# Encoder layer with attention, pooling and a gated feed-forward by seven-product matmuls

A Trainium2 kernel in Tile, and a series of changes to it. Each change is traced through the code, then its result is given.

The kernel splits the operands of its large matmuls into a rounded high part and a low remainder, and forms most of the products with `w_o`, `w_up` and `w_down` as seven block products each. In the up projection, TensorE writes the products to PSUM, and ScalarE and VectorE gather them into `z` tiles, apply `taps` and the gate, and DMAs on the gpsimd queue store the result in the DRAM tiles `gd` and `gd_last`. In the down projection, `factors()` yields a left factor from `gd` and a right factor from `w_down` or `wd_sum` for each chunk `c`, column half `cc` and product `i` but the first four, and `keep_product` accumulates the products in `sums`. `right_tile` rotates its tags through two slots of `pr` and, once `later` is filled, the extra slots of `p4` by `turns`, and `in_turn` chains the weight loads of chunks 0 and 1 on the sync queue. The scheduler creates all semaphores and gives a tile its slot at its first write, once an earlier holder has had its last access.

## The inputs

The reference program's inputs, by name, type and shape:

~~~text
x: float32 [1, 512, 2048]
pre_mix_g: float32 [1, 2048]
w_in: float32 [1, 2048, 4096]
rel_bias: float32 [1, 8, 257]
pool_w: float32 [1, 4, 256, 256]
pool_scale: float32 [1, 1024]
w_o: float32 [1, 2048, 2048]
post_mix_g: float32 [1, 2048]
pre_ffn_g: float32 [1, 2048]
w_up: float32 [1, 2048, 11264]
conv_w: float32 [1, 3, 11264]
conv_b: float32 [1, 11264]
w_down: float32 [1, 5632, 2048]
post_ffn_g: float32 [1, 2048]
~~~

## The kernel

This version passes the check below. Parts that the changes do not touch are left out, as marked.

~~~python
import math
from contextlib import ExitStack
import concourse.bass as bass
import concourse.tile as tile
from concourse import mybir
from concourse._compat import with_exitstack
from concourse.masks import make_identity
F32 = mybir.dt.float32
F32R = mybir.dt.float32r
AF = mybir.ActivationFunctionType
ALU = mybir.AluOpType
AX = mybir.AxisListType
P = 128
S = 512
D = 2048
NT = S // P
KD = D // P
CHUNK = 64
HEADS = 8
DH = 128
ATTN = HEADS * DH
WINDOWS = (2, 4, 8, 16)
F = 5632
KF = F // P
EPS = 1e-6
WARM = 9
NU = KF // 2
EARLY = 5
PAIRED = EARLY - 1
CU = 4
AHEAD = 3
T = S // 2
SCALE = 1.0 / math.sqrt(DH)
PAD = 16
V_PREMIX = 0
V_POSTMIX = V_PREMIX + KD
V_PREFFN = V_POSTMIX + KD
V_PSCALE = V_PREFFN + KD
V_CONV = V_PSCALE + 8
V_ALL = V_CONV + 4 * 2 * KF
def f32(ap):
    return ap.bitcast(F32)
def rows(w, r0, c0, a, b):
    return w[r0:r0 + a * P, c0:c0 + b].rearrange("(a p) c -> p a c", p=P)
class Weights:
    def __init__(self, specs, load, ahead):
        self.specs, self.load, self.ahead, self.tiles, self.used = specs, load, ahead, [], 0
    def prefetch(self, n=None):
        upto = min(len(self.specs), self.used + (self.ahead if n is None else n))
        while len(self.tiles) < upto:
            self.tiles.append(self.load(*self.specs[len(self.tiles)]))
    def get(self, name, ahead=None):
        assert self.specs[self.used][0] == name, (self.specs[self.used][0], name)
        self.used += 1
        self.prefetch(0)
        self.prefetch(ahead)
        tile_, self.tiles[self.used - 1] = self.tiles[self.used - 1], None
        return tile_
@with_exitstack
def encoder_layer(ctx: ExitStack, tc: tile.TileContext, x, xT, vecs, rel, post_mix, post_ffn,
# ... lines 61 to 63 left out
    const = ctx.enter_context(tc.tile_pool(name="const", bufs=1))
    phase = ctx.enter_context(ExitStack())
    big = phase.enter_context(tc.tile_pool(name="big", bufs=1))
    mixing = ctx.enter_context(ExitStack())
    acc = mixing.enter_context(tc.tile_pool(name="acc", bufs=1))
    psum = ctx.enter_context(tc.tile_pool(name="psum", bufs=1, space=bass.MemoryType.PSUM))
    singles = ctx.enter_context(ExitStack())
    def upper(name, stack):
        return stack.enter_context(tc.tile_pool(name=name, bufs=1, space=bass.MemoryType.PSUM, reuse_waits="tile"))
    upper_pool = upper("psb", singles)
    dram = ctx.enter_context(tc.tile_pool(name="dram", bufs=1, space=bass.MemoryType.DRAM))
    cycle = list(range(8))
    def bank(name, at=None):
        if at is None:
            at = cycle.pop(0)
            cycle.append(at)
        pool = psum if at < 2 else upper_pool
        return pool.tile([P, 512], F32, tag=f"ps{at}", bufs=1, name=name)
    def acc8(name, which, dt=F32):
        return acc.tile([P, 2048], dt, tag="acc" + which, bufs=2, name=name)
    def raw4(name):
        return big.tile([P, 1024], F32, tag="raw", bufs=6, name=name)
    def w4(name):
        return big.tile([P, 1024], F32R, tag="w4", bufs=8, name=name)
    vec = const.tile([P, V_ALL], F32, name="vec")
    nc.sync.dma_start(vec[:, :V_CONV], vecs[:, :V_CONV])
    ident = const.tile([P, P], F32, name="ident")
    make_identity(nc, ident)
    ones = const.tile([P, 1], F32, name="ones")
    nc.vector.memset(ones, 1.0)
    early = const.tile([P, P], F32, name="early")
    nc.vector.memset(early, 0.0)
    table = const.tile([P, 1], F32, name="table")
    nc.scalar.activation(table, ones, AF.Copy)
    mhalf = const.tile([P, NT], F32, name="mhalf")
# ... lines 99 to 102 left out
    def col(v, i):
        return vec[:, v + i:v + i + 1]
    def split(hi, lo, src, scale=None):
        if scale is None:
            rounded = nc.scalar.activation(hi, src, AF.Copy)
            split.low = nc.vector.tensor_sub(lo, src, f32(hi)).ins
        else:
            rounded = nc.scalar.activation(hi, src, AF.Copy, scale=scale)
            nc.vector.scalar_tensor_tensor(lo, src, scale, f32(hi), op0=ALU.mult, op1=ALU.subtract)
        split.last = rounded.ins
        return rounded.ins
    def load_w(name, src, a, b, ring=w4):
        n = a * b
        raw, hi, lo = raw4(name + "r"), ring(name + "h"), ring(name + "l")
        load_w.last = nc.sync.dma_start(raw[:, :n].rearrange("p (a b) -> p a b", a=a), src).ins
        split(hi[:, :n], lo[:, :n], raw[:, :n])
        return tuple(v[:, :n].rearrange("p (a b) -> p a b", a=a) for v in (hi, lo))
    def mm3(ps, l, r, first, last):
        nc.tensor.matmul(ps, l[0], r[0], start=first, stop=False)
        nc.tensor.matmul(ps, l[0], r[1], start=False, stop=False)
        nc.tensor.matmul(ps, l[1], r[0], start=False, stop=last)
    def whole(name):
        return big.tile([P, 8 * S], F32R, tag="hT", bufs=4, name=name)
    def hT4(name, shape):
        return whole(name).rearrange("p (s a b) -> p s a b", s=2, a=shape)
    def factor8(v, a):
        return v.rearrange("p (a s b) -> p s a b", s=2, a=a)
    def blk(hT, kb, sl=slice(None)):
        return tuple(hT[kb // 4][:, part, kb % 4, sl] for part in range(2))
    def part(w, *idx):
        return tuple(v[(slice(None),) + idx] for v in w)
    def token_sums(ps, squares):
        for t in range(NT):
            nc.tensor.matmul(ps[:, t:t + 1], squares[:, t * P:(t + 1) * P], ones, start=True, stop=True)
    def rstd(r, ssq):
        nc.vector.tensor_scalar(r, ssq, 1.0 / D, EPS, op0=ALU.mult, op1=ALU.add)
        wo_sums.mark = nc.gpsimd.tensor_tensor(r, r, mhalf[:, :r.shape[-1]], op=ALU.pow).ins
    def spread(ps, r):
        for t in range(NT):
            nc.tensor.transpose(ps[:, t * P:(t + 1) * P], r[:, t:t + 1].to_broadcast([P, P]), ident)
    def halves(name, w, c0, a, b):
        n = KD // a
        return [(f"{name}_{i}", rows(w, i * a * P, c0, a, b), a, b) for i in range(n)]
    def head_cols(what, h):
        return {"q": 0, "k": ATTN, "u": 3 * ATTN}[what] + h * P
    def qk_specs(h):
        return halves(f"q{h}", w_in, head_cols("q", h), 8, P), halves(f"k{h}", w_in, head_cols("k", h), 8, P)
    def v_specs(i):
        return halves(f"v{i}", w_in, 2 * ATTN + i * 512, 2, 512)
    def pm_spec(g):
        return [(f"pm{g}", pool_w[g].rearrange("(a p) c -> p a c", p=P), 2, 256)]
# ... lines 154 to 164 left out
    def wo_quarter(m, kh):
        return w_o[kh * ATTN:(kh + 1) * ATTN, m * ATTN:(m + 1) * ATTN]
    wo_sum = {i: dram.tile([ATTN, ATTN], F32, name=f"wo_sum{i}") for i in (5, 7, 6, 3)}
    wo_factor = {1: wo_quarter(0, 0), 2: wo_quarter(0, 1), 4: wo_quarter(1, 1), **wo_sum}
    WO_ORDER = 1, 2, 6, 7, 4, 5, 3
# ... lines 170 to 173 left out
    def wo_sums():
        def piece(src, r):
            return src[r * 256:(r + 1) * 256, :]
        steps = [(5, wo_quarter(1, 1), 0), (7, wo_quarter(0, 0), 0), (5, wo_quarter(1, 0), 1), (7, wo_quarter(1, 0), 1),
# ... lines 178 to 189 left out
    R = const.tile([P, S], F32, name="R")
    rt = const.tile([P, NT], F32, name="rt")
    const.tile([P, 40], F32, name="place")
# ... lines 193 to 219 left out
    def mix(kb):
        return mixT[kb // 4][:, kb % 4, :]
    with tc.tile_pool(name="p1", bufs=2, reuse_waits="tile") as p1:
        def t512(tag, dt=F32, bufs=2):
            return p1.tile([P, S], dt, tag=tag, bufs=bufs, name=tag)
# ... lines 225 to 234 left out
        recip = p1.tile([P, len(WINDOWS), PAD], F32, name="recip", bufs=1)
# ... lines 236 to 239 left out
        pth = p1.tile([P, 1408], F32R, tag="pth", bufs=1, name="pth")
        ptl = p1.tile([P, 1408], F32R, tag="ptl", bufs=1, name="ptl")
        PT_AT, PT_Q = (0, 512, 896, 1152), (0, P, 2 * P, 2 * P)
# ... lines 243 to 264 left out
        def head(what, h):
            keep(what, h, project(f"{what}{h}"))
# ... lines 267 to 279 left out
        def v_keep(i, ps):
            vh, vl = (acc8(f"v{p}{i}", "B", F32R).rearrange("p (a b) -> p a b", a=NT) for p in "hl")
            for t in range(NT):
                split(vh[:, t, :], vl[:, t, :], ps[t], rt[:, t:t + 1])
            state["v"] = vh, vl
        def load_bias(h):
            state["bias", h] = t512("bias", bufs=1)
            nc.sync.dma_start(state["bias", h], rel[h])
        def scores(h):
# ... lines 289 to 295 left out
            for t in range(NT):
# ... lines 297 to 301 left out
                nm = p1.tile([P, 1], F32, tag="st", bufs=16, name="nm")
                nc.vector.tensor_reduce(nm, s[:, :n], axis=AX.X, op=ALU.max, negate=True)
                sm = p1.tile([P, 1], F32, tag="st", bufs=16, name="sm")
                nc.scalar.activation(s[:, :n], s[:, :n], AF.Exp, bias=nm, accum_out=sm)
                rs = p1.tile([P, 1], F32, tag="st", bufs=16, name="rs")
# ... lines 307 to 329 left out
        def pool_proj(g, j):
            pool_keep(g, j, project(f"u{2 * g + j}"))
        def pool_keep(g, j, ps):
            w = WINDOWS[g]
            u = p1.tile([P, PAD + S], F32, tag="u", bufs=2, name="u")
# ... lines 335 to 337 left out
            while step < w:
                nxt = p1.tile([P, PAD + S], F32, tag="us", bufs=2, name="us")
# ... lines 340 to 343 left out
            edge = p1.tile([P, PAD], F32, tag="uf", bufs=2, name="uf")
# ... lines 345 to 361 left out
        def keep_mix(kb, ps, scale):
            nc.scalar.activation(mix(kb), ps, AF.Copy, scale=scale)
# ... lines 364 to 367 left out
        def spread1():
            spread(psr, rt)
            nc.vector.tensor_copy(R, psr)
# ... lines 371 to 397 left out
        def quarter(k, t, k0, n):
            kb = 8 * k + k0
            return mixT[kb // 4][:, kb % 4:kb % 4 + n, t * T:(t + 1) * T]
        first_h = [t512("s", F32R, bufs=4) for _ in range(4)]
        first_l = [z[:, a * S:(a + 1) * S] for z in (pth, ptl) for a in range(2)]
        def first_factor(kb, tb):
            at = kb % 2 * T + tb * P
            return tuple(v[kb // 2][:, at:at + P] for v in (first_h, first_l))
        for g in range(4):
            hi, lo = (v[g].rearrange("p (a b) -> p a b", a=2) for v in (first_h, first_l))
            split(hi, lo, quarter(0, 0, 2 * g, 2))
        def difference(k0, n):
            b11, b12 = quarter(0, 0, k0, n), quarter(0, 1, k0, n)
            nc.vector.tensor_sub(b11, b11, b12)
        GROUPS = (0, 4), (4, 2), (6, 2)
# ... lines 413 to 423 left out
        def eight(name, v=None):
            v = factor8(whole(name) if v is None else v, 8)
            return [v[:, :, :4, :], v[:, :, 4:, :]]
        wo_f = {i: eight(f"mf{i}") for i in (2, 6, 5, 3)}
        def put(f, k0, n, v):
            hi, lo = (f[k0 // 4][:, half, k0 % 4:k0 % 4 + n, :] for half in range(2))
            split(hi, lo, v)
        def mf(i, k0, n, v):
            put(wo_f[i], k0, n, v)
        def at(f, kb, sl=slice(None)):
            return tuple(f[kb // 4][:, half, kb % 4, sl] for half in range(2))
        def second(k0, n):
            mf(2, k0, n, quarter(1, 0, k0, n))
# ... lines 437 to 470 left out
        def new_banks(name, at):
            return {(cc, t): bank(f"{name}{cc}{t}", at + 2 * cc + t) for cc in range(2) for t in range(2)}
        X = new_banks("mx", 0)
# ... lines 474 to 481 left out
    NC = (NU - 2) // CU
    H, C = S // 2, D // 2
    gd = [[dram.tile([P, CU, 2, H], F32, name=f"gd{c}_{i}") for i in range(2)] for c in range(NC)]
    gd_last = [dram.tile([P, 2, S], F32, name=f"gd{u}") for u in (NU - 2, NU - 1)]
    sums = {n: dram.tile([2 * P, C], F32, name=f"sum{n}") for n in ("11", "16", "53", "74", "57")}
    ctx.enter_context(tc.tile_pool(name="edge", bufs=1, side="right")).tile([P, 56], F32, name="edge")
    pr = ctx.enter_context(tc.tile_pool(name="pr", bufs=2, side="right", reuse_waits="tile"))
    ps_ = phase.enter_context(tc.tile_pool(name="side", bufs=1, side="right", reuse_waits="tile"))
    later, turns = {}, {}
    def side(name):
        return ps_.tile([P, S], F32, tag="side", bufs=1, name=name)
    def right_tile(tag, name, dt=F32R):
        n = turns[tag] = turns.get(tag, -1) + 1
        if later and n % (2 + LATER[tag]) >= 2:
            return later[tag](name, dt)
        return pr.tile([P, CU, S], dt, tag=tag, bufs=2, name=name)
    LATER = {"raw1": 1, "wh": 2, "wl": 1}
    def raw1(name, dt=F32):
        return right_tile("raw1", name, dt)
    def in_turn(dest, src):
        with tc.issue_after(in_turn.last):
            in_turn.last = nc.sync.dma_start(dest, src).ins
        return in_turn.last
    in_turn.last = load_w.last
    def w_block(j, l, c=0, cs=slice(0, C)):
        r = 256 * CU * c
        return w_down[r:r + 256 * CU, l * C + cs.start:l * C + cs.stop].rearrange(
            "(u j p) n -> p u j n", j=2, p=P)[:, :, j, :]
    wd_sum = {i: dram.tile([P, CU, S], F32, name=f"wd_sum{i}") for i in (5, 7, 6, 4)}
    def wd_sums():
        def block(j, l):
            return w_block(j, l, 0, slice(0, S))
        for n, src, add in ((5, block(0, 0), 0), (7, block(0, 1), 0), (5, block(0, 1), 1), (7, block(1, 1), 1),
                            (6, wd_sum[5], 0), (6, block(1, 1), 1), (4, wd_sum[6], 0), (4, block(1, 0), 1)):
            for u in range(0, CU, 2):
                if add:
                    with tc.issue_after(factors.last_add):
                        nc.gpsimd.dma_start(wd_sum[n][:, u:u + 2, :], src[:, u:u + 2, :], accum_op=ALU.add)
                else:
                    with tc.issue_after(factors.last_load):
                        nc.sync.dma_start(wd_sum[n][:, u:u + 2, :], src[:, u:u + 2, :])
                yield
    def right(c, cc):
        cs = slice(cc * S, (cc + 1) * S)
        def load(j, l, ring=None):
            b = (ring or (later["raw2"] if j else raw1))(f"b{j}{l}")
            (nc.sync.dma_start if c > 1 else in_turn)(b, w_block(j, l, c, cs))
            return b
        def first_chunk(i):
            if i in ahead:
                return ahead.pop(i)
            if i in (1, 2):
                return load(i - 1, 0, raw1)
            b = later["raw1" if i in (7, 3) else "raw2"](f"b{i}")
            in_turn(b, w_block(1, 1, c, cs) if i == 3 else wd_sum[i])
            return b
        b = {}
        order = yield
        while True:
            i = order
            if i < 0:
                if c or cc:
                    b[{1: 11, 2: 21}[-i]] = load(-i - 1, 0, raw1)
                else:
                    ahead[-i] = first_chunk(-i)
                order = yield
                continue
            if c == cc == 0:
                v = first_chunk(i)
            else:
                for jl in {1: (11, 12)[:1 + (c > 0)], 5: (11, 12), 7: (22,), 6: (22,), 3: (22,), 2: (21,), 4: (21,)}[i]:
                    if jl not in b:
                        b[jl] = load(jl // 10 - 1, jl % 10 - 1, later["raw1"] if (c, cc, jl) == (0, 1, 12) else None)
                for n, into, other in ((5, 11, 12), (7, 12, 22), (6, 11, 22), (4, 21, 11)):
                    if i == n:
                        nc.vector.tensor_add(b[into], b[into], b[other])
                v = b[{1: 11, 5: 11, 7: 12, 6: 11, 2: 21, 3: 22, 4: 21}[i]]
            if not later and len(firsts) < 2:
                pair = whole("b").rearrange("p (s u n) -> p s u n", s=2, u=CU)
                hi, lo = pair[:, 0], pair[:, 1]
            else:
                hi, lo = right_tile("wh", "bh"), right_tile("wl", "bl")
            split(hi, lo, v)
            order = yield hi, lo
    ORDER, LAST_ORDER = (1, 5, 7, 6, 2, 3, 4), (1, 2, 5, 7, 6, 3, 4)
    def order_of(c, cc):
        return LAST_ORDER if (c, cc) == (NC - 1, 1) else ORDER
    ORDER0 = ((0, 1), (0, 2), (1, 1), (1, 2), *((cc, i) for cc in range(2) for i in (5, 7, 6, 3, 4)))
    DEST = {1: "16", 5: "57", 7: "57", 6: "16", 2: "11", 3: "53", 4: "74"}
    ADDED = {2: 1, 3: 5, 4: 7}
    kept, begun, ahead = {}, set(), {}
    def multiply(l, r):
        ps = [bank(f"p{t}") for t in range(2)]
        for u in range(CU):
            for t in range(2):
                mm3(ps[t], part(l, u, slice(t * P, (t + 1) * P)), part(r, u), u == 0, u == CU - 1)
        return ps
    def keep_product(c, cc, i, ps):
        if i in ADDED:
            v = u = kept.pop((cc, ADDED[i]))
            if i == 2 and (not c or order_of(c, cc) is LAST_ORDER):
                v = later["part"]("part")
            for t in range(2):
                nc.vector.tensor_add(v[:, t, :], ps[t], u[:, t, :])
        else:
            v = later["part"]("part")
            for t in range(2):
                nc.scalar.activation(v[:, t, :], ps[t], AF.Copy)
            kept[cc, i] = v
        n = DEST[i]
        dest = sums[n][:, cc * S:(cc + 1) * S].rearrange("(t p) n -> p t n", p=P)
        if (n, cc) in begun:
            nc.gpsimd.dma_start(dest, v, accum_op=ALU.add)
        else:
            nc.gpsimd.dma_start(dest, v)
            begun.add((n, cc))
    x2d = [dram.tile([P, D], F32, name=f"x2d{t}") for t in range(2, NT)]
    def hold(tag, name, dt=F32R):
        return pr.tile([P, CU, S], dt, tag=tag, bufs=2, name=name)
    def hold_factor(tag, name):
        return [factor8(hold(tag, f"{name}{i}").rearrange("p a b -> p (a b)"), 4) for i in range(2)]
    def hold_rows(tag, name):
        return [hold(tag, f"{name}{i}", F32).rearrange("p a b -> p (a b)") for i in range(2)]
    class Factors:
        AHEAD, LOOK = 4, 6
        def __init__(self):
# ... lines 608 to 625 left out
            self.homes = []
        def block(self, k, m, kh):
            return w_up[k // 2, k % 2, m, kh]
        def source(self, k, i):
# ... lines 630 to 638 left out
        LOADS = {"x": (1, 1), "w": (1, 1), "y": (0, 0), "z": (0, 1), "v": (1, 0), "u": (0, 1)}
        def ahead(self, k, v):
            self.raw[k, "x"] = v
            nc.sync.dma_start(v, self.block(k, 1, 1))
            self.add(k, "x", 1, 0)
        def load(self, k, i):
            what = "u" if i == 3 and k in (1, 2, 3, 4) else self.source(k, i)
            if (k, what) in self.raw:
                return True
            in_x = what == "x" and k >= 2 or what == "w" and k == self.last
            held, n = (self.held["x"], 3) if in_x else (self.held["r"], 6)
            if len(held) >= n and held[-n] in self.raw:
                return False
            if in_x and p3 is None:
                return False
            held.append((k, what))
            v = raw_x("wx") if in_x else raw4("w" + what)
            self.last_load = in_turn(v, self.block(k, *self.LOADS[what]))
            self.raw[k, what] = v
            if what == "x" and k in self.alone:
                self.add(k, "x", 1, 0)
            if what == "v":
                self.add(k, "v", 0, 0)
            return True
        def add(self, k, what, m, kh):
            self.last_add = nc.gpsimd.dma_start(self.raw[k, what], self.block(k, m, kh), accum_op=ALU.add).ins
        def make(self, k, i):
# ... lines 666 to 683 left out
            self.made.append(tuple(v.rearrange("p (a b) -> p a b", a=8) for v in (hi, lo)))
        def prefetch(self, n):
            upto = self.used + n + max(0, 2 - self.used)
            while n > 0 and len(self.made) < min(len(self.order), upto):
                self.look(upto + self.LOOK)
                self.make(*self.order[len(self.made)])
            if n > 0:
                self.look(upto + self.LOOK)
        def begin(self, homes):
            self.homes = homes
            while self.homes:
                self.look(len(self.made) + 1)
                self.make(*self.order[len(self.made)])
        def look(self, upto):
            while self.loaded < min(len(self.order), upto) and self.load(*self.order[self.loaded]):
                self.loaded += 1
        def get(self, n=AHEAD):
            self.used += 1
            self.prefetch(0)
            self.prefetch(n)
            v, self.made[self.used - 1] = self.made[self.used - 1], None
            return v
    def flat(v):
        return v.rearrange("p a b -> p (a b)")
# ... lines 708 to 710 left out
    def raw_x(name):
        return p3.tile([P, 1024], F32, tag="x", bufs=3, name=name)
    HOMES = {(0, "12"): 4, (1, "12"): 5, (2, "12"): 6, (3, "12"): 7, (4, "12"): 1,
# ... lines 714 to 716 left out
    def half_bank(k, i):
        tag = {5: "57", 7: "57", 1: "12", 2: "12", 6: "6", 3: "34", 4: "34"}[i]
        if (k, i) == (3, 6):
            return banks[2, "6"][0], slice(T, S)
        if (k, tag) not in banks:
            banks[k, tag] = bank(f"q{tag}_{k}", HOMES[k, tag]),
        return banks[k, tag][0], slice(T, S) if i in (7, 2, 4) else slice(0, T)
    def pair_bank(k, i):
        tag = "57" if i in (5, 7) else "34"
        if (k, tag) not in banks:
            n = 2 if tag == "57" else k % 2
            banks[k, tag] = pairs.tile([P, 2, S], F32, tag=f"pair{n}", bufs=1, name=f"q{tag}_{k}")
        return banks[k, tag][:, int(i in (7, 4)), :]
    def begin_z(k):
        z = zs[k] = flat(new_z())
        q12 = banks.pop((k, "12"))[0]
        nc.scalar.activation(z[:, 3 * T:], q12[:, :T], AF.Copy)
        nc.vector.tensor_add(z[:, :T], q12[:, T:], z[:, 3 * T:])
    def begin_one(k):
        z, q1 = flat(new_z()), banks.pop((k, "1"))
        zs[k] = z
        begin_one.copied = nc.scalar.activation(z[:, 3 * T:], q1[:, :T], AF.Copy).ins
        begin_one.added = nc.vector.tensor_add(z[:, 3 * T:], q1[:, T:], z[:, 3 * T:]).ins
    def begin_two(k):
        z, q2 = zs[k], banks.pop((k, "2"))
        nc.vector.tensor_add(z[:, :T], q2[:, :T], z[:, 3 * T:])
        nc.vector.tensor_add(z[:, :T], q2[:, T:], z[:, :T])
    def keep_pair(k):
        q57 = banks.pop((k, "57"))
        t57[k] = v = side("t57").rearrange("p (a b) -> p a b", a=2)
        copied = nc.scalar.activation(v, q57[:, :, :T], AF.Copy).ins
        return copied, nc.vector.tensor_add(v, q57[:, :, T:], v).ins
    def finish_six(k):
        z, q6, t = zs[k], banks.pop((k, "6")), t57.pop(k)
        v2 = z[:, 3 * T:]
        for half in range(2):
            nc.vector.tensor_add(v2, q6[:, half * T:(half + 1) * T], v2)
        nc.vector.tensor_add(z[:, T:3 * T].rearrange("p (a b) -> p a b", a=2), t,
                             v2[:, None, :].to_broadcast([P, 2, T]))
        nc.vector.tensor_add(v2, t[:, 0, :], z[:, 2 * T:3 * T])
    def done_bank(k, tag):
        return banks.pop((k, tag))[0]
    def begin_first():
        a, b = zs[0] = R, side("z0")
        q12 = done_bank(0, "12")
        nc.scalar.activation(b[:, T:], q12[:, :T], AF.Copy)
        nc.vector.tensor_add(a[:, :T], q12[:, T:], b[:, T:])
    def keep_first():
# ... lines 765 to 768 left out
        nc.vector.tensor_add(b[:, :T], q57[:, T:], b[:, T:])
        return nc.vector.tensor_add(b[:, T:], q57[:, :T], b[:, :T]).ins
    def keep_six(k):
        if k not in zs:
            begin_z(k)
        z = zs[k]
        if k == 3:
            q6 = done_bank(2, "6")[:, T:]
        elif k == 2:
            q6 = banks[2, "6"][0]
        else:
            q6 = done_bank(k, "6")
        q57, v2 = done_bank(k, "57"), z[:, 3 * T:]
        nc.vector.tensor_add(v2, q6[:, :T], v2)
        nc.vector.tensor_add(z[:, T:3 * T].rearrange("p (a b) -> p a b", a=2),
                             q57.rearrange("p (a b) -> p a b", a=2),
                             v2[:, None, :].to_broadcast([P, 2, T]))
        nc.vector.tensor_add(v2, q57[:, :T], z[:, 2 * T:3 * T])
    def both(f, kb):
        return f[kb // 4][:, :, kb % 4, :]
    def seven(k, i):
        w = factors.get(Factors.AHEAD - {(PAIRED, 7): 1, (EARLY, 1): 2, (end - 1, 5): 1, (end - 1, 7): 2}.get((k, i), 0))
        if k < PAIRED or k == PAIRED and i < 3:
            ps, half = half_bank(k, i)
            for kb in range(8):
                mm3(ps[:, half], part(w, kb), at(h_f[i], kb), kb == 0, kb == 7)
            return
        if i in (1, 2, 6):
            ps = banks[k, str(i)] = bank(f"q{i}_{k}", int(i == 2))
        else:
            ps = pair_bank(k, i)
        def wide(kb):
            nc.tensor.matmul(ps.rearrange("p (a b) -> p a b", a=2), w[0][:, kb], both(h_f[i], kb),
                             start=kb == 0, stop=kb == 7)
        for kb in range(7):
            wide(kb)
        for kb in range(8):
            nc.tensor.matmul(ps[:, :T], w[1][:, kb], at(h_f[i], kb)[0], start=False, stop=False)
        wide(7)
    m = [None] * NT
    for i, tag in ((7, "wl"), (4, "wh")):
        wo_f[i] = hold_factor(tag, f"mf{i}")
    pp, gain = hold_rows("raw1", "pp")
    nc.sync.dma_start(gain, post_mix[None, :].to_broadcast([P, D]))
    for group in GROUPS:
        mf(7, *group, quarter(0, 1, *group))
    for group in GROUPS:
        mf(4, *group, quarter(1, 0, *group))
    with tc.tile_pool(name="p2", bufs=1, reuse_waits="tile") as p2:
        ssq = p2.tile([P, NT, 4], F32, name="ssq")
        ssq2 = p2.tile([P, NT, 2], F32, name="ssq2")
        rms = [[p2.tile([P, 1], F32, name=f"r{n}{t}") for t in range(NT)] for n in "mx"]
        def square(t, n, v):
            nc.scalar.activation(side("junk"), v, AF.Square, accum_out=ssq[:, t, n:n + 1])
        def first_half(cc):
            return slice(cc * S, (cc + 1) * S)
        def second_half(cc):
            return slice((2 + cc) * S, (3 + cc) * S)
        def weigh(t, n, v, out):
            if n < 2:
                nc.vector.tensor_mul(out, v, gain[:, n * S:(n + 1) * S])
            else:
                nc.vector.scalar_tensor_tensor(out, v, -1.0, gain[:, n * S:(n + 1) * S], op0=ALU.mult, op1=ALU.mult)
# ... lines 832 to 857 left out
        def rstd2(r, parts):
            nc.vector.reduce_sum(r, parts, axis=AX.X)
            rstd(r, r)
        def load_x(t):
            xs = hold_rows("wl", f"x{t}")
            for j in range(2):
                nc.sync.dma_start(xs[j], x[(2 * t + j) * P:(2 * t + j + 1) * P, :])
            return xs
# ... lines 866 to 901 left out
        for n, first_bank in ((2, 4), (6, 0), (7, 4), (4, 0)):
            B = new_banks(f"m{n}", first_bank)
# ... lines 904 to 916 left out
        for n in (5, 3):
            B = new_banks(f"m{n}", 4 if n == 5 else 0)
# ... lines 919 to 927 left out
                    def after(t):
                        mixed(3, 1, t, ps[t])
                        xn.append(norm(1, t, xs, "AA"))
# ... lines 931 to 944 left out
        h0 = h0[-1]
        for i, tag in ((7, "wl"), (6, "wh"), (4, "raw1")):
            h_f[i] = hold_factor(tag, f"h{i}")
        def pieces(op):
            return [op(*(h[k][:, k0:k0 + 4, :] for k in range(2) for h in (h0, h1))) for k0 in (0, 4)]
        def combine(i, op):
            for k0, v in zip((0, 4), pieces(op)):
                put(h_f[i], k0, 4, v)
        def minus(a, b, out):
            nc.vector.tensor_sub(out, a, b)
            return out
        def minus_sum(a, b, out):
            nc.vector.scalar_tensor_tensor(out, a, -1.0, b, op0=ALU.mult, op1=ALU.subtract)
            return out
        rest = iter(factors.order[2 * EARLY:])
        combine(5, lambda b11, b12, b21, b22: minus(b11, b12, b11))
        combine(7, lambda b11, b12, b21, b22: minus(b22, b12, b12))
        seven(*next(rest))
        combine(6, lambda b11, b12, b21, b22: minus_sum(b11, b22, b11))
        with tc.issue_after(split.low):
            pieces(lambda b11, b12, b21, b22: minus_sum(b11, b21, b21))
        seven(*next(rest))
        combine(3, lambda b11, b12, b21, b22: b22)
        seven(*next(rest))
        seven(*next(rest))
        with tc.issue_after(keep_first()):
            combine(4, lambda b11, b12, b21, b22: b21)
    mixing.close()
    p3 = phase.enter_context(tc.tile_pool(name="p3", bufs=2, reuse_waits="tile"))
    def taps(z, b, c):
        v = [col(V_CONV, 4 * b + i) for i in range(4)]
        nc.scalar.activation(c, z, AF.Identity, scale=v[2], bias=v[3])
        nc.vector.scalar_tensor_tensor(c[:, 1:], z[:, :S - 1], v[1], c[:, 1:], op0=ALU.mult, op1=ALU.add)
        nc.vector.scalar_tensor_tensor(c[:, 2:], z[:, :S - 2], v[0], c[:, 2:], op0=ALU.mult, op1=ALU.add)
    def new_z():
        return p3.tile([P, 2, S], F32, tag="z", name="z")
    def gate(u, z):
        a = p3.tile([P, 2, S], F32, tag="ca", name="ca")
        for j in range(2):
            taps(z[j], 2 * u + j, a[:, j, :])
        nc.scalar.activation(flat(a), flat(a), AF.Gelu_apprx_tanh)
        return a
    def product(u, g, z):
        for j in range(2):
            c = p3.tile([P, S], F32, tag="cb", name="cb")
            taps(z[j], KF + 2 * u + j, c)
            nc.vector.tensor_mul(g[:, j, :], g[:, j, :], c)
        if u < NC * CU:
            for i in range(2):
                nc.gpsimd.dma_start(gd[u // CU][i][:, u % CU, :, :], g[:, :, i * H:(i + 1) * H])
        else:
            nc.gpsimd.dma_start(gd_last[u - NC * CU], g)
    def rows_of(z):
        return z if isinstance(z, tuple) else (z[:, :S], z[:, S:])
    def keep_all(k):
        z = zs.pop(k)
        if k == 0:
            q34 = done_bank(k, "34")
            for v, half in ((z[0][:, T:], slice(0, T)), (z[1][:, :T], slice(T, S))):
                nc.vector.tensor_add(v, q34[:, half], v)
        elif k < PAIRED:
            nc.vector.tensor_add(z[:, T:3 * T], done_bank(k, "34"), z[:, T:3 * T])
        else:
            q34, v = banks.pop((k, "34")), z[:, T:3 * T].rearrange("p (a b) -> p a b", a=2)
            for half in range(2):
                nc.vector.tensor_add(v, q34[:, :, half * T:(half + 1) * T], v)
# ... lines 1011 to 1024 left out
    def first_left():
        def load(i, j):
            v = raw4(f"a{i}{j}").rearrange("p (u n) -> p u n", u=CU)
            in_turn(v, gd[0][i][:, :, j, :])
            return v
        def parts(v):
            hi, lo = (w4(f"a{p}").rearrange("p (u n) -> p u n", u=CU) for p in "hl")
            split(hi, lo, v)
            return hi, lo
        for j in range(2):
            yield parts(load(0, j))
    for _ in range(2):
        new_z()
    for _ in range(2):
        p3.tile([P, 2, S], F32, tag="ca", name="ca")
# ... lines 1040 to 1042 left out
    for r in rights:
        next(r)
    def next_first():
        cc, i = ORDER0[len(firsts)]
        r = rights[cc].send(i)
        firsts.append((cc, i, firsts[i - 1][2] if cc else next(lefts), r))
    up_banks, done = ctx.enter_context(ExitStack()), {}
    summing = wd_sums()
    for k, i in rest:
        if k == PAIRED and pairs is None:
            singles.close()
            pairs = up_banks.enter_context(
                tc.tile_pool(name="pairs", bufs=1, space=bass.MemoryType.PSUM, reuse_waits="tile"))
            for n in (1, 2, 0):
                pairs.tile([P, 2, S], F32, tag=f"pair{n}", bufs=1, name="place")
        seven(k, i)
        if k > PAIRED and i == 1:
            begin_one(k)
            if k == EARLY:
                with tc.issue_after(begin_one.copied), tc.issue_after(begin_one.added):
                    factors.prefetch(Factors.AHEAD - 1)
        if k > PAIRED and i == 2:
            begin_two(k)
        done.setdefault(k, set()).add(i)
        if i == 1 and k > EARLY:
            next(summing, None)
        if k >= PAIRED and i in (5, 7) and {5, 7} <= done[k]:
            copied, added = keep_pair(k)
            if k == end - 1:
                with tc.issue_after(copied), tc.issue_after(added):
                    factors.prefetch(Factors.AHEAD)
        if (k, i) == (end, 7):
            finish_six(k)
            next_first()
        if (k, i) == (end, 4):
            for n in (1, 2):
                rights[0].send(-n)
        if (k, i) in ((end, 2), (end - 1, 3)):
            with tc.issue_after(split.last), tc.issue_after(split.low):
                next_first()
        if (k, i) == (end - 1, 3):
            for n in (1, 2):
                rights[1].send(-n)
        if (k, i) == (2, 6):
            continue
        if i == 6:
            if k == 3:
                keep_six(2)
            if k < PAIRED:
                keep_six(k)
            elif k < end:
                finish_six(k)
            if k == 1:
                begin_z(2)
        if i == (4 if k < 2 else 3):
            keep_all(k)
        if (k, i) == (end, 3):
            next_first()
            if k == 1:
                begin_z(3)
# ... lines 1103 to 1106 left out
    cycle[:] = 6, 7, 0, 1, 4, 5, 2, 3
    firsts = [(cc, i, multiply(l, r)) for cc, i, l, r in firsts]
    phase.close()
    with tc.tile_pool(name="p4", bufs=2, reuse_waits="tile") as p4:
        def ring(tag, shape, n):
            return lambda name, dt=F32: p4.tile([P, *shape], dt, tag=tag, bufs=n, name=name)
        raw2 = later["raw2"] = ring("raw2", (CU, S), 2)
        half_g = ring("g", (CU, 2, H), 2)
        slot_h, slot_l = ring("ah", (CU, H), 8), ring("al", (CU, H), 8)
        scratch = ring("scratch", (CU, H), 1)
        product_part = later["part"] = ring("part", (2, S), 5)
        for tag, n in LATER.items():
            later[tag] = ring(tag, (CU, S), n)
        for r in (later["wh"], raw2, half_g, later["raw1"], product_part, later["wl"], slot_h, slot_l, scratch):
            r("place")
        def left(c):
            def load(i):
                g = half_g(f"gc{i}")
                (nc.sync.dma_start if c > 1 else in_turn)(g, gd[c][i])
                return [g[:, :, j, :] for j in range(2)]
            if c > 1:
                i = yield
            (a11, a12), (a21, a22), s = load(0), load(1), scratch("s")
            v, state = {1: a11, 2: a12, 3: a12, 5: s, 7: a21, 6: s, 4: a22}, None
            if c < 2:
                i = yield
            while True:
                if i in (5, 7) and state is None:
                    nc.vector.tensor_sub(s, a22, a21)
                    state = "n1"
                if i == 5 and state == "s2" or i == 6:
                    nc.vector.scalar_tensor_tensor(s, s, -1.0, a11, op0=ALU.mult, op1=ALU.subtract)
                    state = "n1" if i == 5 else "s2"
                if i == 7:
                    nc.vector.tensor_sub(a21, a11, a21)
                if i == 3:
                    nc.vector.scalar_tensor_tensor(a12, a12, -1.0, s, op0=ALU.mult, op1=ALU.subtract)
                hi, lo = slot_h("ah", F32R), slot_l("al", F32R)
                split(hi, lo, v[i])
                i = yield hi, lo
        def factors():
            nonlocal right_split
            for c in range(NC):
                ls, made = left(c), {}
                rs = rights
                if c:
                    rs = [right(c, cc) for cc in range(2)]
                    for r in rs:
                        next(r)
                if c == 1:
                    turns["raw1"] += 1
                    rs[0].send(-1)
                elif not c:
                    for n in (5, 7, 6):
                        rs[0].send(-n)
                next(ls)
                for cc, i in [(cc, i) for cc in range(2) for i in order_of(c, cc)] if c else ORDER0[4:]:
                    r = rs[cc].send(i)
                    right_split = split.last
                    if i not in made:
                        made[i] = ls.send(i)
                    yield c, cc, i, made[i], r
        ready, right_split = [], None
        def next_product():
            c, cc, i, l, r = ready.pop(0)
            keep_product(c, cc, i, multiply(l, r))
        def keep_first_of(n):
            for _ in range(n):
                with tc.issue_after(right_split or split.last), tc.issue_after(split.last), tc.issue_after(split.low):
                    keep_product(0, *firsts.pop(0))
        keep_first_of(2)
        for f in factors():
            ready.append(f)
            keep_first_of(min(1, len(firsts)))
            if len(ready) > AHEAD:
                next_product()
        def last_g(i):
            v, hi, lo = scratch("gr"), slot_h("gh", F32R), slot_l("gl", F32R)
            v, hi, lo = (t.rearrange("p a b -> p (a b)").rearrange("p (j n) -> p j n", j=2) for t in (v, hi, lo))
            nc.sync.dma_start(v, gd_last[i])
            split(hi, lo, v)
            return hi, lo
        def last_w(i, cb, both):
            v = (slot_h, slot_l)[i]("wr").rearrange("p a b -> p (a b)").rearrange("p (j n) -> p j n", j=2)
            nc.sync.dma_start(v, rows(w_down, 256 * (NU - 2 + i), 512 * cb, 2, 512))
            hi, lo = both[:, :2, :], both[:, 2:, :]
            split(hi, lo, v)
            return hi, lo
        gs, ws = [last_g(0), last_g(1)], {}
        for i in range(2):
            ws[i, 0] = last_w(i, 0, raw1("wb", F32R))
        while ready:
            next_product()
        for k, (cb, i) in enumerate((cb, i) for cb in range(1, 4) for i in range(2)):
            ws[i, cb] = last_w(i, cb, right_tile(("raw1", "wh", "wl", "wh", "wl", "wh")[k], "wb"))
        def row(ring_, name):
            return ring_(name).rearrange("p a b -> p (a b)")
        gains = [row(r, "gain") for r in (slot_h, slot_l)]
        for i in range(2):
            nc.sync.dma_start(gains[i], post_ffn[None, i * C:(i + 1) * C].to_broadcast([P, C]))
        def load_sum(n, t, dest=None):
            if dest is None:
                dest = row((slot_h, slot_l)[t], f"sum{n}{t}")
            nc.sync.dma_start(dest, sums[n][t * P:(t + 1) * P, :])
            return dest
        y = [ring_(f"y{t}").rearrange("p a b -> p (a b)") if t < 2 else
# ... lines 1213 to 1219 left out
        def blocks(t):
            sizes = [512] * 3 + ([256] * 2 if t == NT - 1 else [512])
            ends = [sum(sizes[:i + 1]) for i in range(len(sizes))]
            return [slice(e - n, e) for e, n in zip(ends, sizes)]
        def piece(tag, bufs, n=S):
            return p4.tile([P, n], F32, tag=tag, bufs=bufs, name=tag)
        parts, scaled, ssqs, befores = [[] for _ in range(NT)], [[] for _ in range(NT)], {}, {}
        def last(t, cols):
            ps = bank(f"yl{t}")[:, :cols.stop - cols.start]
            for i in range(2):
# ... lines 1230 to 1265 left out
        def minus_both(v, a, b):
            nc.vector.scalar_tensor_tensor(v, a, -1.0, b, op0=ALU.mult, op1=ALU.subtract)
# ... lines 1268 to 1295 left out
def kernel(x, pre_mix_g, w_in, rel_bias, pool_w, pool_scale, w_o, post_mix_g,
# ... lines 1297 to 1304 left out
    def cols(v):
        return v.reshape(-1, P).T
# ... lines 1307 to 1319 left out
    for name, a in ins.items():
        a = np.ascontiguousarray(a)
        arrays[f"in_{name}"] = a
        aps.append(nc.dram_tensor(f"in_{name}", a.shape, mybir.dt.from_np(a.dtype), kind="ExternalInput").ap())
    out = nc.dram_tensor("out_0", (S, D), F32, kind="ExternalOutput").ap()
# ... lines 1325 to 1329 left out
~~~

## The check

Each version is built for the chip and then run in the instruction-level simulator with its race detector on. The run must end, and the outputs must be finite and agree with the reference within bounds. A version can fail by a data race (a PSUM bank conflict among them), a semaphore race, a deadlock, NaN or inf, wrong values, a read of memory that it has not written, or a refusal by the build. The simulator fills memory that was never written with NaN and refuses most reads of bytes that still belong to an earlier tile. Tile gives a tile its slot at its first write; tiles of one tag take their slots in the order in which the code first writes them, while other ready work may be reordered; a deadlock over slots is found when the kernel is built.

## Change 1, to the kernel above

~~~diff
--- before.py
+++ after.py
@@ -528,10 +528,8 @@
             (nc.sync.dma_start if c > 1 else in_turn)(b, w_block(j, l, c, cs))
             return b
         def first_chunk(i):
-            if i in ahead:
-                return ahead.pop(i)
             if i in (1, 2):
-                return load(i - 1, 0, raw1)
+                return ahead.pop(i, None) or load(i - 1, 0, raw1)
             b = later["raw1" if i in (7, 3) else "raw2"](f"b{i}")
             in_turn(b, w_block(1, 1, c, cs) if i == 3 else wd_sum[i])
             return b
@@ -1156,13 +1154,13 @@
                 if c == 1:
                     turns["raw1"] += 1
                     rs[0].send(-1)
-                elif not c:
-                    for n in (5, 7, 6):
-                        rs[0].send(-n)
-                next(ls)
+                if c:
+                    next(ls)
                 for cc, i in [(cc, i) for cc in range(2) for i in order_of(c, cc)] if c else ORDER0[4:]:
                     r = rs[cc].send(i)
                     right_split = split.last
+                    if (c, cc, i) == (0, 0, 5):
+                        next(ls)
                     if i not in made:
                         made[i] = ls.send(i)
                     yield c, cc, i, made[i], r
~~~

The change stops loading the right blocks 5, 7 and 6 ahead in chunk 0 and starts `left(0)` only after the right factor 5 is split. Two things are to be checked: whether `left(0)` has issued its `half_g` loads before `ls.send(5)` uses them, and whether no load in the new `in_turn` order waits for a slot that only a later load's user frees.

`ORDER0[4:]` begins with `(0, 5)`. There `rs[cc].send(i)` loads and splits `b5`. Then `next(ls)` runs `left(0)` as far as the `yield` under `if c < 2:`, so `load(0)` and `load(1)` have issued `gc0` and `gc1` into the two `half_g` slots. Only afterwards does `ls.send(i)` trace `nc.vector.tensor_sub(s, a22, a21)`, which is ordered after `gc1` as its reader. For later chunks, `if c:` still starts the generator before the loop.

The `in_turn` order is now `b5`, `gc0`, `gc1`, `b7`, `b6`, `b3`, `b4`, then blocks 12 and 22 of `rights[1]`. `b5` and `b6` fill the two `raw2` slots; `b4` waits for the split of `b5`, block 22 for that of `b6`. `b7` takes the one `later["raw1"]` slot; `b3` waits for the split of `b7`, block 12 for the split of `b3`. That last split has `wl` turn 5, and 5 % 3 = 2 is the single `later` slot, freed by product 5, whose inputs come from `b5` and `gc1`. Each wait ends in a load that stands earlier in the order.

Verdict: it passes the check.

Result: the version passed the check.

## Change 2, on top of change 1

~~~diff
--- before.py
+++ after.py
@@ -549,7 +549,7 @@
             else:
                 for jl in {1: (11, 12)[:1 + (c > 0)], 5: (11, 12), 7: (22,), 6: (22,), 3: (22,), 2: (21,), 4: (21,)}[i]:
                     if jl not in b:
-                        b[jl] = load(jl // 10 - 1, jl % 10 - 1, later["raw1"] if (c, cc, jl) == (0, 1, 12) else None)
+                        b[jl] = load(jl // 10 - 1, jl % 10 - 1)
                 for n, into, other in ((5, 11, 12), (7, 12, 22), (6, 11, 22), (4, 21, 11)):
                     if i == n:
                         nc.vector.tensor_add(b[into], b[into], b[other])
~~~

The change drops the special case that put block 12 of chunk 0's second column half in `later["raw1"]`, so it follows the `raw1` rotation. Two things are to be checked: whether `turns["raw1"]` still leads chunk 1 to slots that come free in order, and whether block 12 gets a slot held by neither `b[11]` nor `b[21]` while those are still to be read.

The four `send(-n)` calls before `p4` take turns 0 to 3 of `raw1`, and block 12 of `rights[1]` now takes turn 4. `turns["raw1"] += 1` makes 5, so chunk 1's first `b[11]` takes turn 6 and its block 12 turn 7, both in `pr`; the second half takes 8 in `later` and 9 in `pr`. Each of these loads is traced after the last reads of the tile that held its slot before, so the rotation itself leads chunk 1 into no circle. It does need chunk 0 to finish.

Turn 4 gives 4 % 3 = 1, below 2, so block 12 asks for one of the two `pr` slots. They are held by `b[11]` and `b[21]` of `rights[1]`. `b[11]` is still an operand of order 5's `nc.vector.tensor_add(b[into], b[into], b[other])`, whose other operand is block 12. `b[21]` is kept for order 4's add, which reads the `b[11]` that order 5 has updated. Block 12's load therefore waits for a release of `b[11]` or `b[21]`, and both releases wait for an add that needs block 12. No other slot of the tag exists in `pr`.

Verdict: it deadlocks.

Result: the version deadlocked.

~~~text
DeadlockException: Deadlock detected!
Tile b01_13260 (needed by I-13261, InstDMACopy from kernel.py::503) is waiting for a slot of tag 'raw1' of pool 'pr' (bufs=2); all of that tag's slots are held by b00_12905, b10_12907.
If the tiles on a line above must be live at the same time, raise bufs= for their tag or give some of them another tag.
  line 1323, in kernel: with tile.TileContext(nc) as tc:
~~~

## Change 3, on top of change 1

~~~diff
--- before.py
+++ after.py
@@ -507,19 +507,17 @@
         r = 256 * CU * c
         return w_down[r:r + 256 * CU, l * C + cs.start:l * C + cs.stop].rearrange(
             "(u j p) n -> p u j n", j=2, p=P)[:, :, j, :]
-    wd_sum = {i: dram.tile([P, CU, S], F32, name=f"wd_sum{i}") for i in (5, 7, 6, 4)}
+    wd_sum = {i: dram.tile([P, CU, C], F32, name=f"wd_sum{i}") for i in (5, 7, 6, 4)}
     def wd_sums():
-        def block(j, l):
-            return w_block(j, l, 0, slice(0, S))
-        for n, src, add in ((5, block(0, 0), 0), (7, block(0, 1), 0), (5, block(0, 1), 1), (7, block(1, 1), 1),
-                            (6, wd_sum[5], 0), (6, block(1, 1), 1), (4, wd_sum[6], 0), (4, block(1, 0), 1)):
-            for u in range(0, CU, 2):
+        for n, src, add in ((5, w_block(0, 0), 0), (7, w_block(0, 1), 0), (5, w_block(0, 1), 1), (7, w_block(1, 1), 1),
+                            (6, wd_sum[5], 0), (6, w_block(1, 1), 1), (4, wd_sum[6], 0), (4, w_block(1, 0), 1)):
+            for u in range(CU):
                 if add:
                     with tc.issue_after(factors.last_add):
-                        nc.gpsimd.dma_start(wd_sum[n][:, u:u + 2, :], src[:, u:u + 2, :], accum_op=ALU.add)
+                        nc.gpsimd.dma_start(wd_sum[n][:, u, :], src[:, u, :], accum_op=ALU.add)
                 else:
                     with tc.issue_after(factors.last_load):
-                        nc.sync.dma_start(wd_sum[n][:, u:u + 2, :], src[:, u:u + 2, :])
+                        nc.sync.dma_start(wd_sum[n][:, u, :], src[:, u, :])
                 yield
     def right(c, cc):
         cs = slice(cc * S, (cc + 1) * S)
@@ -529,27 +527,27 @@
             return b
         def first_chunk(i):
             if i in (1, 2):
-                return ahead.pop(i, None) or load(i - 1, 0, raw1)
-            b = later["raw1" if i in (7, 3) else "raw2"](f"b{i}")
-            in_turn(b, w_block(1, 1, c, cs) if i == 3 else wd_sum[i])
+                return ahead.pop((cc, i), None) or load(i - 1, 0, raw1)
+            b = (raw1 if i in (7, 3) else later["raw2"])(f"b{i}")
+            in_turn(b, w_block(1, 1, c, cs) if i == 3 else wd_sum[i][:, :, cs])
             return b
         b = {}
         order = yield
         while True:
             i = order
+            if i < 0 and c:
+                b[11] = load(0, 0)
+            elif i < 0:
+                ahead[cc, -i] = first_chunk(-i)
             if i < 0:
-                if c or cc:
-                    b[{1: 11, 2: 21}[-i]] = load(-i - 1, 0, raw1)
-                else:
-                    ahead[-i] = first_chunk(-i)
                 order = yield
                 continue
-            if c == cc == 0:
+            if c == 0:
                 v = first_chunk(i)
             else:
-                for jl in {1: (11, 12)[:1 + (c > 0)], 5: (11, 12), 7: (22,), 6: (22,), 3: (22,), 2: (21,), 4: (21,)}[i]:
+                for jl in {1: (11, 12), 5: (11, 12), 7: (22,), 6: (22,), 3: (22,), 2: (21,), 4: (21,)}[i]:
                     if jl not in b:
-                        b[jl] = load(jl // 10 - 1, jl % 10 - 1, later["raw1"] if (c, cc, jl) == (0, 1, 12) else None)
+                        b[jl] = load(jl // 10 - 1, jl % 10 - 1)
                 for n, into, other in ((5, 11, 12), (7, 12, 22), (6, 11, 22), (4, 21, 11)):
                     if i == n:
                         nc.vector.tensor_add(b[into], b[into], b[other])
~~~

The change widens each `wd_sum` to both column halves, so chunk 0's second half also reads it, and lets `raw1` tiles follow the rotation. Two things are to be checked: whether the `next(summing, None)` calls run every step of `wd_sums()` before `wd_sum[i]` is read, and whether each `raw1` tile's slot is released by reads that do not wait on that tile.

`wd_sums()` has 8 entries and now yields once for each `u in range(CU)`, so 32 steps. `next(summing, None)` runs at `i == 1` for each `k > EARLY`. `w_up[k // 2, k % 2, m, kh]` with `NU` = 22 gives `k` from 0 to 43, hence 38 calls for `k` from 6 to 43. All 32 steps are traced in that loop, and outside `wd_sums()` itself `wd_sum[i]` is read only under `p4`, after it. The scheduler orders these accesses to a DRAM tile.

Under `if c == 0:` both halves use `first_chunk`, so each chunk 0 tile is read by one `split` and nothing keeps `b[11]` or `b[21]` alive. Turns 0 to 3 are the early blocks. Blocks 7 and 3 take 4 (`pr`) and 5 (`later`), then 6 and 7 (`pr`). Turns 4 and 6 need the splits of turns 2 and 3, traced by `next_first()`; turn 7 needs the split of turn 4. The extra count skips 8. Chunk 1 takes 9 and 10, then 11 in `later` and 12 in `pr`. The second half's loads are traced after the first half's order 4, the last reader of its `b[11]`. The `wh` and `wl` slots of a split are freed by products of earlier factors, so every release depends on earlier loads alone.

Verdict: it passes the check.

Result: the version passed the check.
